# A change to a kernel

A Trainium2 kernel in Tile. Each change is traced through the code before it is run; then its result is given, and at the end why.

## The inputs

From the reference program:

~~~python
D_MODEL = 1024
BATCH = 1
SEQ = 1024
DEPTH = 1
DEC_BATCH = 8
DEC_SEQ = 8
PAST_LEN = 4096
PAGE_SIZE = 128
N_HEADS = 16
N_KV_HEADS = 4
HEAD_DIM = 64
Q_PER_KV = N_HEADS // N_KV_HEADS
ATTN_WIDTH = N_HEADS * HEAD_DIM
KV_WIDTH = N_KV_HEADS * HEAD_DIM
WINDOW = 128
BLOCK = 128
SSM_WIDTH = D_MODEL // 2
SSM_GROUP = 16
SSM_GROUPS = SSM_WIDTH // SSM_GROUP
SSM_STATE = 64
DT_MIN = 1e-3
DT_MAX = 1e-1
D_FF = 2816
IN_WIDTH = ATTN_WIDTH + 2 * KV_WIDTH + SSM_WIDTH + 2 * D_MODEL
SPLIT_POINTS = (
    ATTN_WIDTH,
    ATTN_WIDTH + KV_WIDTH,
    ATTN_WIDTH + 2 * KV_WIDTH,
    ATTN_WIDTH + 2 * KV_WIDTH + SSM_WIDTH,
    ATTN_WIDTH + 2 * KV_WIDTH + SSM_WIDTH + D_MODEL,
)
RMS_EPS = 1e-6
NEG_BIG = -1e30
kernel_name = 'hybrid_swa_sink_s5_macaron_step'
~~~

The reference program's inputs, by name, type and shape:

~~~text
x_prompt: float32 [1, 1024, 1024]
x_sample: float32 [8, 8, 1024]
cache_k_win: float32 [1, 8, 128, 4, 64]
cache_v_win: float32 [1, 8, 128, 4, 64]
state_ssm_re: float32 [1, 8, 32, 64]
state_ssm_im: float32 [1, 8, 32, 64]
ffn_a_norm: float32 [1, 1024]
ffn_a_gate: float32 [1, 1024, 2816]
ffn_a_up: float32 [1, 1024, 2816]
ffn_a_down: float32 [1, 2816, 1024]
mix_norm: float32 [1, 1024]
w_in: float32 [1, 1024, 4096]
attn_sinks: float32 [1, 16]
ssm_lambda_re: float32 [1, 32, 64]
ssm_lambda_im: float32 [1, 32, 64]
ssm_log_dt: float32 [1, 32]
ssm_b_re: float32 [1, 32, 64, 16]
ssm_b_im: float32 [1, 32, 64, 16]
ssm_c_re: float32 [1, 32, 16, 64]
ssm_c_im: float32 [1, 32, 16, 64]
ssm_d: float32 [1, 512]
glu_a: float32 [1, 512, 1024]
glu_b: float32 [1, 512, 1024]
w_out: float32 [1, 1024, 1024]
ffn_b_norm: float32 [1, 1024]
ffn_b_gate: float32 [1, 1024, 2816]
ffn_b_up: float32 [1, 1024, 2816]
ffn_b_down: float32 [1, 2816, 1024]
final_norm: float32 [1024]
~~~

## The kernel

This version passes the check below. Parts that the changes do not touch are left out, as marked.

~~~python
import math
from contextlib import ExitStack
import concourse.bass as bass
import concourse.tile as tile
from concourse import mybir
F32 = mybir.dt.float32
F32R = mybir.dt.float32r
AF = mybir.ActivationFunctionType
OP = mybir.AluOpType
D = 1024
KC = 8
QC = 272
HC = 2 * QC
CH = {0: (0, 384), 1: (384, 384), 2: (768, 320), 10: (0, QC), 11: (QC, QC), 12: (2 * QC, QC), 13: (3 * QC, QC)}
CP, CQ = (0, 1, 2), (10, 11, 12, 13)
NFF = 22
T = 1088
NB = 43
NG = 32
PI2 = 2.0 * math.pi
C14 = round(PI2 * 2 ** 14) / 2 ** 14
MAG = 1.5 * 2 ** 23
M14 = 1.5 * 2 ** 9
EULER = 2.7182817459106445
ECORR = 1.0 - math.log(2.7182817459106445)
PIC = 3.1415925
SINP = (-0.16666666663888147, 0.00833333276964552, -0.00019841086748891826, 2.7536476959619314e-06, -2.408051997348688e-08)
COSP = (-0.4999999999987348, 0.04166666662974876, -0.0013888887143655312, 2.4801285575157165e-05, -2.7533740469382463e-07,
        2.002749730920881e-09)
C_ID, C_SW, C_IO, C_SG, C_NS, C_PM, C_N1 = 0, 128, 256, 384, 385, 386, 388
M_P, M_SC, M_SN, M_SEL, C_N2 = 0, 384, 512, 1024, 1088
NEG = -8e30
def constants():
    import numpy as np
    p = np.arange(128)
    c1 = np.zeros((128, C_N1), np.float32)
    c1[:, C_ID:C_ID + 128] = np.eye(128)
    c1[p, C_SW + (p + 64) % 128] = 1.0
    c1[:, C_IO:C_IO + 128] = np.arange(128)
    c1[:, C_SG] = np.where(p < 64, -1.0, 1.0)
    c1[:, C_NS] = -c1[:, C_SG]
    par = (p // 16) % 2
    c1[:, C_PM] = par == 0
    c1[:, C_PM + 1] = par == 1
    c2 = np.zeros((128, C_N2), np.float32)
    x = np.arange(384)
    c2[:, M_P:M_P + 384] = np.where((x >= p[:, None]) & (x <= p[:, None] + 128), 0.0, NEG)
    t = p % 8
    c2[:, M_SC:M_SC + 128] = np.where(p[None, :] >= t[:, None], 0.0, NEG)
    b, bb, j = np.meshgrid(np.arange(8), np.arange(8), np.arange(8), indexing="ij")
    ok = (b == bb)[None] & (j[None] <= t[:, None, None, None])
    c2[:, M_SN:M_SN + 512] = np.where(ok, 0.0, NEG).reshape(128, 512)
    g, pr, tt = p // 32, (p // 8) % 2, p % 8
    c2[p, M_SEL + g * 16 + pr * 8 + tt] = 1.0
    return c1, c2
class Kern:
    def __init__(s, ctx, tc, a, o):
        s.ctx, s.tc, s.nc, s.a, s.o = ctx, tc, tc.nc, a, o
        E = ctx.enter_context
        s.cst = E(tc.tile_pool(name="cst", bufs=1))
        s.per = E(tc.tile_pool(name="per", bufs=1))
        s.psum = E(tc.tile_pool(name="psum", bufs=1, space=bass.MemoryType.PSUM))
        s.dram = E(tc.tile_pool(name="dram", bufs=1, space=bass.MemoryType.DRAM))
        E(tc.manual_schedule())
        s.hh, s.hl = {}, {}
# ... lines 66 to 71 stand in the diff
    def bank(s, tag, name):
        return s.psum.tile([128, 512], F32, tag=tag, bufs={"d": 3, "a": 2, "b": 2, "m": 1}[tag], name=name)
    def B(s, shape, name, dt=F32R):
        return s.per.tile(shape, dt, tag="B", bufs=NB, name=name)
    def t(s, name, n=408):
        return s.per.tile([128, n], F32, tag="t", bufs=6, name=name)
    def sm(s, shape, name, dt=F32):
        return s.per.tile(shape, dt, tag="s", bufs=5, name=name)
    def small(s, shape, name, bufs=1):
        return s.per.tile(shape, F32, tag="sm_" + name, bufs=bufs, name=name)
    def dr(s, shape, name):
        return s.dram.tile(shape, F32, name=name)
    def split(s, raw, hi, lo, eng=None):
        s.nc.scalar.activation(hi, raw, AF.Copy)
        (eng or s.nc.vector).tensor_sub(lo, raw, hi.bitcast(F32))
    def mm3(s, ps, ops, every=8, more=False):
        n = 3 * len(ops)
        i = 0
        for wh, wl, xh, xl in ops:
            for w, x in ((wh, xh), (wh, xl), (wl, xh)):
                s.nc.tensor.matmul(ps, w, x, start=i == 0 and not more, stop=i == n - 1, skip_group_check=more)
                i += 1
                if i % every == 0 and i < n:
# ... lines 95 to 107 stand in the diff
    def consts(s):
        nc = s.nc
        s.c1 = s.cst.tile([128, C_N1], F32, name="c1")
        nc.scalar.dma_start(s.c1[:, C_ID:C_ID + 128], s.a["c1"][:, C_ID:C_ID + 128])
        one = s.cst.tile([128, 1], F32, name="one")
        nc.vector.memset(one, 0.0)
        nc.scalar.activation(one, one, AF.Silu)
        s.id = s.c1[:, C_ID:C_ID + 128]
        s.sgn = s.c1[:, C_SG:C_SG + 1]
        s.gains = s.cst.tile([128, 4, KC], F32, name="gains")
        s.grow = s.sm([32, 128], "grow")
        for i, n in enumerate(("ffn_a_norm", "mix_norm", "ffn_b_norm", "final_norm")):
            g = s.a[n] if n == "final_norm" else s.a[n][0]
            nc.scalar.dma_start(s.grow[8 * i:8 * i + 8, :], g.rearrange("(k p) -> k p", p=128))
        s.mhalf = s.cst.tile([128, 5], F32, name="mhalf")
        nc.vector.memset(s.mhalf, -0.5)
        s.ones = s.cst.tile([128, 1], F32, name="ones")
        nc.vector.memset(s.ones, 1.0)
    def rstd_of(s, c, ms, ph):
        r = s.small([128, 3], "rstd", 2)
        s.nc.gpsimd.tensor_tensor(r, ms, s.mhalf[:, 0:3], op=OP.pow)
        return r
    def spread(s, c, r, ph):
        ps = s.bank("m", f"rbc{ph}_{c}")
        for i, m in s.tiles_of(c):
            s.nc.tensor.transpose(ps[:, i * 128:i * 128 + m], r[:m, i:i + 1].to_broadcast([m, 128]), s.id[:m, :m])
        return ps
    def h_of(s, c, k, rbc, g, eng=None):
        o, n = CH[c]
        if k not in s.hh:
            s.hh[k], s.hl[k] = s.B([128, T], f"hh{k}"), s.B([128, T], f"hl{k}")
        t = s.t(f"hraw{g}_{c}_{k}")
        s.nc.vector.scalar_tensor_tensor(t[:, :n], s.x[k][:, o:o + n], s.gains[:, g, k:k + 1], rbc[:, :n], op0=OP.mult, op1=OP.mult)
        s.split(t[:, :n], s.hh[k][:, o:o + n], s.hl[k][:, o:o + n], eng or s.nc.gpsimd)
    def hsplit(s, sub, op, raw, eng):
        hi, lo = s.B([128, 4, QC], f"{op}h{sub}"), s.B([128, 4, QC], f"{op}l{sub}")
        s.split(raw, hi, lo, eng)
        s.hop[sub, op] = hi, lo
    def hop_steps(s, sub, R):
        V = s.nc.vector
        t = {}
        def get(k):
            return t[k] if k in t else R[k]
        def sum(n, a, b, into):
            def f():
                x = s.B([128, 4, QC], f"{n}raw{sub}", F32) if into is None else get(into)
                V.tensor_sub(x, get(a), get(b))
                t[n] = x
            return f
        def hi(n, k):
            def f():
                s.hop[sub, n] = s.B([128, 4, QC], f"{n}h{sub}"), s.B([128, 4, QC], f"{n}l{sub}")
                s.nc.scalar.activation(s.hop[sub, n][0], get(k), AF.Copy)
            return f
        def lo(n, k):
            def f():
                V.tensor_sub(s.hop[sub, n][1], get(k), s.hop[sub, n][0].bitcast(F32))
                s.hopl.add((sub, n))
            return f
        return [sum("t1", (1, 0), (0, 0), (0, 0)), sum("t2", (1, 1), "t1", None), hi("t2", "t2"), sum("t3", (1, 1), (1, 0), (1, 0)),
                lo("t2", "t2"), hi("t1", "t1"), sum("t4", (0, 1), "t2", "t2"), lo("t1", "t1"), hi("t3", "t3"), hi("t4", "t4"), lo("t3", "t3"),
                lo("t4", "t4")]
    def need_op(s, sub, op):
        while (sub, op) not in s.hop or op[0] == "t" and (sub, op) not in s.hopl:
            if s.pending:
                s.pop()
            else:
                s.low.pop(0)()
        return s.hop[sub, op]
    def quarters(s, sub):
        return {(e, i): s.B([128, 4, QC], f"raw{e}{i}_{sub}", F32) for e in range(2) for i in range(2)}
    def normed(s, c):
        sub, e = divmod(c - 10, 2)
        o = CH[c][0]
        if e == 0:
            s.R = s.quarters(sub)
        R = s.R
        def raw(k, rbc):
            s.nc.vector.scalar_tensor_tensor(R[e, k // 4][:, k % 4, :], s.x[k][:, o:o + QC], s.gains[:, 2, k:k + 1], rbc[:, :QC], op0=OP.mult, op1=OP.mult)
        s.pending += s.norm_steps(c, "o", 2, raw)
        if sub and e:
            def spill():
                s.x_spill()
                s.x = {}
# ... lines 192 to 198 stand in the diff
        xt, w, wr = {}, {}, {}
        def load(i):
            m = 128 if i < 8 else 64
            t = s.B([128, D], f"xt{i}", F32)
            src = s.a["x_prompt"][0, i * 128:(i + 1) * 128, :] if i < 8 else s.a["x_sample"].rearrange("b t d -> (b t) d")
            nc.sync.dma_start(t[:m], src)
            xt[i] = t, m
        def wload(j):
            st = {}
            for n in ("gate", "up"):
                s.wtile(s.a[f"ffn_a_{n}"][0, :, j * 128:(j + 1) * 128], f"{n}c{j}", st, n)
                wr[j, n] = st[n]
                w[j, n] = s.B([128, KC, 128], f"{n}c{j}h"), s.B([128, KC, 128], f"{n}c{j}l")
        def whi(j, n, i):
            q = slice(4 * i, 4 * i + 4)
            A.activation(w[j, n][0][:, q], wr[j, n][:, q], AF.Copy)
        def wlo(j, n, i):
            q = slice(4 * i, 4 * i + 4)
            V.tensor_sub(w[j, n][1][:, q], wr[j, n][:, q], w[j, n][0][:, q].bitcast(F32))
        for i in range(3):
            load(i)
        wload(0)
        load(3)
        load(4)
        wload(1)
        for i in range(5, 9):
            load(i)
        nc.sync.dma_start(s.c1[:, C_SW:], s.a["c1"][:, C_SW:])
        X = [s.B([128, 2, HC], f"x0_{q}", F32) for q in range(4)]
        Y = {}
        ssq = [s.small([128, 2, 4], f"sqx{i}") for i in range(3)]
        ms = [s.small([128, 4], f"msx{i}") for i in range(3)]
        grp = {i: (0, i) if i < 3 else (1, i - 3) if i < 5 else (2, i - 5) for i in range(9)}
        for q in range(3):
            V.memset(ssq[q], 0.5)
        def stats(i):
            t, m = xt[i]
            q, n = grp[i]
            j1, j2 = s.sm([128, 512], f"junk{i}"), s.sm([128, 512], f"junka{i}")
            V.scalar_tensor_tensor(j1[:m], t[:m, 0:512], 1.0, t[:m, 0:512], op0=OP.mult, op1=OP.mult, accum_out=ssq[q][:m, 0, n:n + 1])
            A.activation(j2[:m], t[:m, 512:1024], AF.Square, accum_out=ssq[q][:m, 1, n:n + 1])
        def rstd(q):
            V.tensor_add(ms[q], ssq[q][:, 0, :], ssq[q][:, 1, :])
            V.tensor_scalar(ms[q], ms[q], 1.0 / D, 1e-6, op0=OP.mult, op1=OP.add)
            P.tensor_tensor(ms[q], ms[q], s.mhalf[:, 0:4], op=OP.pow)
        def tr(ps, c, i, k):
            t, m = xt[i]
            TE.transpose(ps[:, c:c + m], t[:m, k * 128:(k + 1) * 128], s.id[:m, :m])
        T0 = {(0, 0): 0, (0, 1): 2, (1, 0): 4, (1, 1): 6}
        rb, R, bt = {}, {}, {}
        def bc(sub, e):
            i0 = T0[sub, e]
            ps = s.bank("m", f"rbp{sub}{e}")
            for i in range(i0, min(i0 + 3, 9)):
                q, n = grp[i]
                m = xt[i][1]
                TE.transpose(ps[:, (i - i0) * 128:(i - i0) * 128 + m], ms[q][:m, n:n + 1].to_broadcast([m, 128]), s.id[:m, :m])
            o = sub * HC + e * QC - i0 * 128
            rb[sub, e] = ps[:, o:o + QC]
        def raw(sub, e, k):
            if (sub, e, k // 4) not in R:
                R[sub, e, k // 4] = s.B([128, 4, QC], f"raw{e}{k // 4}_{sub}", F32) if sub == 0 else Y[e, k // 4]
            r = R[sub, e, k // 4]
            x = X[k // 2][:, k % 2, e * QC:(e + 1) * QC] if sub == 0 else r[:, k % 4, :]
            V.scalar_tensor_tensor(r[:, k % 4, :], x, s.gains[:, 0, k:k + 1], rb[sub, e], op0=OP.mult, op1=OP.mult)
        def hilo(sub, e, k, n, lo):
            op = f"b{k // 4 + 1}{e + 1}"
            if (sub, op) not in s.hop:
                s.hop[sub, op] = s.B([128, 4, QC], f"{op}h{sub}"), s.B([128, 4, QC], f"{op}l{sub}")
            h, l = (t[:, k % 4:k % 4 + n, :] for t in s.hop[sub, op])
            r = R[sub, e, k // 4][:, k % 4:k % 4 + n, :]
            if lo:
                V.tensor_sub(l, r, h.bitcast(F32))
            else:
                A.activation(h, r, AF.Copy)
        def spill(sub, q):
            d = s.xd
            if sub == 0:
                nc.sync.dma_start(d[2 * q:2 * q + 2, :, 0:HC].rearrange("k p t -> p k t"), X[q])
            else:
                e, i = divmod(q, 2)
                nc.sync.dma_start(d[4 * i:4 * i + 4, :, HC + e * QC:HC + (e + 1) * QC].rearrange("k p t -> p k t"), Y[e, i])
        def xcopy(k, c0, ps, eng):
            n = ps.shape[1]
            while n:
# ... lines 284 to 327 left out
        def hstep(sub, i):
            if sub not in hs:
                hs[sub] = s.hop_steps(sub, {(e, i): R[sub, e, i] for e in range(2) for i in range(2)})
# ... lines 331 to 334 left out
        def put(p, k, f, *args):
            todo.setdefault((p, k), []).append(lambda: f(*args))
        def puts(where, steps):
            steps = list(steps)
            for p, k, n in where:
                for _ in range(n):
                    put(p, k, *steps.pop(0))
            assert not steps
        def feed(sub, e):
            r, h, l = [(raw, sub, e, k) for k in range(KC)], [(hilo, sub, e, 2 * k, 2, False) for k in range(4)], [(hilo, sub, e, 2 * k, 2, True) for k in range(4)]
            return [r[0], r[1], h[0], r[2], r[3], l[0], h[1], r[4], r[5], l[1], h[2], r[6], r[7], l[2], h[3], l[3]]
        raw(0, 0, 0)
        hilo(0, 0, 0, 1, False)
        wlo(0, "gate", 0)
        hilo(0, 0, 0, 1, True)
        wlo(0, "up", 0)
        raw(0, 0, 1)
        for k in range(1, KC):
            put(0, k - 1, hilo, 0, 0, k, 1, False)
            if k + 1 < KC:
                put(0, k - 1, raw, 0, 0, k + 1)
            put(0, k - 1, hilo, 0, 0, k, 1, True)
        puts([(0, 1, 1), (0, 2, 1), (0, 5, 1), (0, 6, 1), (1, 0, 1), (1, 1, 1)], [(whi, j, n, i) for j, i in ((0, 1), (1, 0), (1, 1)) for n in ("gate", "up")])
        puts([(0, 2, 1), (0, 3, 1), (0, 6, 1), (0, 7, 1), (1, 2, 1), (1, 3, 1)], [(wlo, j, n, i) for j, i in ((0, 1), (1, 0), (1, 1)) for n in ("gate", "up")])
        puts([(0, 2, 1), (0, 3, 1), (0, 4, 1), (0, 5, 1)], [(tr34, h) for h in (3, 0, 1, 2)])
        puts([(0, 6, 1), (0, 7, 1)], [(xc34, k) for k in (6, 7)])
        puts([(0, 7, 1), (1, 0, 1), (1, 1, 1)], [(stats, 3), (stats, 4), (rstd, 1)])
        puts([(1, k, 1) for k in range(6)], [(xc34, k) for k in range(6)])
        put(1, 4, bc, 0, 1)
        puts([(1, 5, 3), (1, 6, 4), (1, 7, 3), (2, 0, 2), (2, 1, 2), (2, 2, 1), (2, 3, 1)], feed(0, 1))
        puts([(2, q, 1) for q in range(4)], [(spill, 0, q) for q in range(4)])
        for k in range(KC):
            put(2, k, tr5, k)
            put(2 + (k + 1) // 8, (k + 1) % 8, xc5, k)
        puts([(2, 5, 2), (3, 1, 2)], [(spill, 1, q) for q in (0, 2, 1, 3)])
        puts([(2, 4, 1), (2, 5, 1), (2, 6, 1), (2, 7, 1), (3, 0, 1)], [(stats, i) for i in range(5, 9)] + [(rstd, 2)])
        puts([(2, 3, 1), (2, 5, 1), (2, 6, 1), (4, 2, 1), (4, 5, 2), (5, 1, 1), (5, 3, 1), (5, 4, 2), (6, 1, 1), (6, 4, 1)], [(hstep, 0, i) for i in range(12)])
        put(3, 2, bc, 1, 0)
        puts([(3, 4, 3), (3, 5, 4), (3, 6, 3), (3, 7, 4), (4, 0, 1), (4, 1, 1)], feed(1, 0))
        put(4, 0, g.load)
        put(4, 1, bc, 1, 1)
        puts([(4, 3, 3), (4, 4, 4), (4, 6, 3), (5, 0, 4), (5, 2, 2)], feed(1, 1))
        puts([(6, 0, 1), (6, 2, 1), (6, 3, 1), (6, 5, 1), (7, 0, 1), (7, 2, 1)], [(hstep, 1, i) for i in range(6)])
        puts([(6, 6, 1), (6, 7, 1), (7, 1, 1), (7, 3, 1), (7, 4, 1), (7, 6, 1), (7, 7, 1)], [(nextp,)] * 7)
        s.pending += [lambda i=i: hstep(1, i) for i in (7, 6, 8, 10, 9, 11)]
        def before(p, k):
            for f in todo.get((p, k), ()):
                f()
        for _ in s.plain("a", w, hid, before):
            pass
        for _ in prep:
            pass
    def sq_add(s, c, m, ph):
        nc = s.nc
        o, n = CH[c]
        if m == 0:
            s.sq[c] = s.t(f"sqsum{ph}_{c}")
            nc.scalar.activation(s.sq[c][:, :n], s.x[m][:, o:o + n], AF.Square)
            return
        t = s.t(f"sqt{ph}_{c}_{m}")
        nc.scalar.activation(t[:, :n], s.x[m][:, o:o + n], AF.Square)
        s.sq_flush()
        s.sqp = c, n, t
    def sq_flush(s):
        if s.sqp:
            c, n, t = s.sqp
            s.nc.vector.tensor_add(s.sq[c][:, :n], s.sq[c][:, :n], t[:, :n])
            s.sqp = None
    def norm_steps(s, c, ph, g, raw=None):
        nc = s.nc
        st = {}
        sq = s.sq[c]
        def one():
            ps = s.bank("m", f"ssp{ph}_{c}")
            for i, m in s.tiles_of(c):
                nc.tensor.matmul(ps[:m, i:i + 1], sq[:, i * 128:i * 128 + m], s.ones, start=True, stop=True)
            ms = s.small([128, 3], "ms", 2)
            for i, m in s.tiles_of(c):
                if m < 128:
                    nc.vector.memset(ms[:, i:i + 1], 1.0)
                nc.vector.tensor_scalar(ms[:m, i:i + 1], ps[:m, i:i + 1], 1.0 / D, 1e-6, op0=OP.mult, op1=OP.add)
            st["r"] = s.rstd_of(c, ms, ph)
        def two():
            st["rbc"] = s.spread(c, st["r"], ph)
        def h(k):
# ... lines 420 to 426 stand in the diff
    def wtile(s, src, name, st, key):
        r = s.B([128, KC, 128], "r" + name, F32)
        s.nc.sync.dma_start(r, src.rearrange("(k p) f -> p k f", p=128))
        st[key] = r
    def wsplit(s, st, key, shape, name, eng=None):
        hi, lo = s.B(shape, name + "h"), s.B(shape, name + "l")
        s.split(st[key], hi, lo, eng)
        st[key] = hi, lo
    def hops(s, w, c, w2=None):
        o, n = CH[c]
        h, l = w
# ... lines 438 to 447 stand in the diff
                        for ps, n in ((pg, "gate"), (pu, "up")):
                            wh, wl = (t[:, k, :] for t in w[j, n])
                            for i, (l, r) in enumerate(((wh, xh), (wl, xh), (wh, xl))):
# ... lines 451 to 457 stand in the diff
                    h = hid[j][:, o:o + QC]
                    s.nc.scalar.activation(h, pg[:, :QC], AF.Silu)
                    s.nc.vector.tensor_mul(h, h, pu[:, :QC])
                    if e:
                        s.nc.gpsimd.dma_start(s.hd[j, :, sub * HC:(sub + 1) * HC], hid[j][:, sub * HC:(sub + 1) * HC])
                    p += 1
            del s.hop[sub, "b12"]
    def plain_unit(s, ph):
        w, wr, hid = {}, {}, {}
        class U:
            long = True
            def load(u):
                s.hop, s.hopl = {}, set()
                u.more(0)
            def more(u, j):
                st = {}
                for n in ("gate", "up"):
                    s.wtile(s.a[f"ffn_{ph}_{n}"][0, :, j * 128:(j + 1) * 128], f"{n}c{ph}{j}", st, n)
                    wr[j, n] = st[n]
            def split(u, j, n, i):
                if not i:
                    w[j, n] = s.B([128, KC, 128], f"{n}c{ph}{j}h"), s.B([128, KC, 128], f"{n}c{ph}{j}l")
                q = slice(4 * i, 4 * i + 4)
                h, l = w[j, n]
                s.split(wr[j, n][:, q], h[:, q], l[:, q])
            def prep(u):
                for i in range(2):
# ... lines 485 to 501 stand in the diff
        steps = []
        for n in range(N):
            steps += [("P1", n)] + ([("D", n - 1)] if n else []) + [(k, n) for k in ("P6", "P5", "P27")]
        steps.append(("D", N - 1))
        made = {"P1": ("a11",), "D": ("a22", "s4"), "P6": ("s2",), "P5": ("s1",), "P27": ("s3", "a12")}
        def load(n):
            if n >= N:
                return
            j = units[n][0][0]
            st_ = {}
            for w in ("gate", "up"):
                s.wtile(s.a[f"ffn_{ph}_{w}"][0, :, j * 128:(j + 1) * 128], f"{w}{ph}{j}_{n}", st_, w)
            raw[n] = st_["gate"], st_["up"]
        def sums(kind, n):
            g, u = raw[n][:2]
            if kind == "P6":
                s1 = s.sm([128, 4, 128], f"s1{ph}{n}")
                V.tensor_add(s1, u[:, 0:4], u[:, 4:8])
                V.tensor_sub(u[:, 0:4], g[:, 0:4], u[:, 0:4])
                V.tensor_sub(g[:, 0:4], s1, g[:, 0:4])
                raw[n] = g, u, s1
            if kind == "D":
                V.tensor_sub(g[:, 4:8], g[:, 4:8], g[:, 0:4])
        def source(name, n):
            g, u = raw[n][:2]
            return {"a11": g[:, 0:4], "s2": g[:, 0:4], "a12": g[:, 4:8], "s4": g[:, 4:8], "s3": u[:, 0:4], "a22": u[:, 4:8],
                    "s1": raw[n][2] if len(raw[n]) > 2 else None}[name]
        def tasks(i):
            out = []
            if 0 <= i < len(steps):
                k2, n2 = steps[i]
                for name in made[k2]:
                    def hi(name=name, n=n2):
                        w = s.B([128, 2, 4, 128], f"{name}{ph}{n}")
                        A.activation(w[:, 0], source(name, n), AF.Copy)
                        ops[n, name] = w
                    def lo(name=name, n=n2):
                        w = ops[n, name]
                        V.tensor_sub(w[:, 1], source(name, n), w[:, 0].bitcast(F32))
                    out += [hi, lo]
            if i + 1 < len(steps):
                kind, n = steps[i + 1]
                if kind in ("P6", "D"):
                    out.append(lambda: sums(kind, n))
            return out
        def prod(ps, n, a, sub, b, more):
            w = ops[n, a]
            bh, bl = s.need_op(sub, b)
            yield from s.mm3(ps[:, :QC], [(w[:, 0, k, :], w[:, 1, k, :], bh[:, k, :], bl[:, k, :]) for k in range(4)], 6, more)
        def half(j, sub):
            if j not in hid:
                hid[j] = s.B([128, T], f"hid{ph}{j}", F32)
            o = sub * HC
            return hid[j][:, o:o + QC], hid[j][:, o + QC:o + HC]
        def p1(n, e):
            j, sub = units[n][e]
            x = s.bank("ab"[n % 2], f"X{ph}{j}_{sub}")
            h1, h2 = half(j, sub)
            st[n, e] = d = {"X": x, "h1": h1, "h2": h2}
            yield from prod(x, n, "a11", sub, "b11", False)
            A.activation(h1, x[:, :QC], AF.Copy)
            yield
        def p6(n, e):
            j, sub = units[n][e]
            d = st[n, e]
            yield from prod(d["X"], n, "s2", sub, "t2", True)
            d["u"] = s.t(f"u{ph}{j}_{sub}")[:, :QC]
            A.activation(d["u"], d["X"][:, :QC], AF.Copy)
            yield
        def p5(n, e):
            j, sub = units[n][e]
            d = st[n, e]
            d["V"] = s.bank("d", f"V{ph}{j}_{sub}")
            yield from prod(d["V"], n, "s1", sub, "t1", False)
            yield
        def p2(n, e):
            j, sub = units[n][e]
            d = st[n, e]
            y = s.bank("d", f"Y{ph}{j}_{sub}")
            yield from prod(y, n, "a12", sub, "b21", False)
# ... lines 582 to 584 left out
        def p7(n, e):
            j, sub = units[n][e]
# ... lines 587 to 591 left out
        def p4(n, e):
            j, sub = units[n][e]
# ... lines 594 to 597 left out
        def p3(n, e):
            j, sub = units[n][e]
# ... lines 600 to 607 left out
        class U:
            long = True
            def load(u):
                load(0)
# ... lines 612 to 616 left out
            def main(u):
                s.hop_live = True
                for i, (kind, n) in enumerate(steps):
                    if kind == "P1":
                        load(n + 1)
                    es = range(len(units[n]))
                    if kind in ("P1", "P6", "P5"):
                        parts = [{"P1": p1, "P6": p6, "P5": p5}[kind](n, e) for e in es]
                    elif kind == "P27":
# ... lines 626 to 631 left out
                    for p in parts:
                        for _ in p:
                            done += 1
                            while fs and len(fs) > (total - done) * 2:
                                fs.pop(0)()
                            if fs:
                                fs.pop(0)()
                            yield None if n < N - 1 else "load" if kind in ("P1", "P6") or i < len(steps) - 3 else "open"
# ... lines 640 to 646 left out
    def d_unit(s, ph, js, last=None):
        nc = s.nc
        stt = {}
        class U:
            st = stt
            def load(u):
# ... lines 653 to 672 left out
            def one(u, m, c):
# ... lines 674 to 681 left out
            def main(u):
                if last is None:
                    order = [(0, 0), (0, 1), (1, 0), (1, 1), (0, 2), (1, 2)] + [(m, c) for m in range(2, KC) for c in range(3)]
                    for i, (m, c) in enumerate(order):
                        yield from u.one(m, c)
# ... lines 687 to 689 left out
                for c in range(3):
                    for m in range(KC):
                        yield from u.one(m, c)
# ... lines 693 to 695 left out
                    s.pending += s.norm_steps(c, *last)
        return U()
    def last_unit(s, ph, js):
# ... lines 699 to 703 left out
        def main():
# ... lines 705 to 716 left out
            for i in range(9):
# ... lines 718 to 721 left out
                two = s.small([128, 2], "ssq2", 2)
                for hf in range(2):
# ... lines 724 to 728 left out
                    A.activation(jk[:m], x[:m, sl], AF.Square, accum_out=two[:m, hf:hf + 1])
                    if hf == 0 and i:
                        out(i - 1)
                    if hf:
                        rstd(i, m, two)
                    yield
            out(8)
        def rstd(i, m, two):
            ms, rs[i] = s.small([128, 1], "msf", 2), s.small([128, 1], "rf", 2)
            V.tensor_add(ms[:m], two[:m, 0:1], two[:m, 1:2])
# ... lines 739 to 750 left out
    def ssm_setup(s):
# ... lines 752 to 758 left out
        def P():
            return prm[:, free.pop(0), :]
# ... lines 761 to 767 left out
        with nc.allow_non_contiguous_dma(reason="one value per channel"):
# ... lines 769 to 990 left out
    def load_u(s):
        s.U = []
        for j in range(4):
# ... lines 994 to 996 left out
            s.U.append(u)
# ... lines 998 to 1028 left out
    def ssm_core(s):
# ... lines 1030 to 1032 left out
        batches, tabs, load = s.batches, s.tabs, s.tab_load
# ... lines 1034 to 1085 left out
        for i in range(len(batches) + 1):
            if i + 2 < len(batches):
                load(i + 2)
# ... lines 1089 to 1091 left out
            while not (fe and be):
# ... lines 1093 to 1126 left out
    def u_unit(s, ms):
        nc = s.nc
        st = {}
        class U:
            def load(u):
# ... lines 1132 to 1163 left out
    def kv_unit(s):
        nc = s.nc
        st = {}
        class U:
            def load(u):
# ... lines 1169 to 1194 left out
    def col_unit(s, col, name, evac, end=None):
        st = {}
        class U:
            def load(u):
# ... lines 1199 to 1335 left out
    def attn_pv(s):
        p = s.pc
        if p:
            while not all(s.tgc.get(f, 0) > p[4] // 3 for f in (2 * p[3], 2 * p[3] + 1)):
# ... lines 1340 to 1489 left out
    def y_load(s):
        s.yr = []
        for k in range(4):
# ... lines 1493 to 1495 left out
            s.yr.append(y)
    def y_split(s):
        s.yh, s.yl = [], []
        for k in range(4):
# ... lines 1500 to 1505 left out
            s.yh.append(hi)
            s.yl.append(lo)
            yield
    def glu_unit(s, m):
        nc = s.nc
        V, A = nc.vector, nc.scalar
        st = {}
        class U:
            def load(u):
                r = s.B([128, 2, 4, 128], f"rglu{m}", F32)
                for i, n in enumerate(("glu_a", "glu_b")):
                    nc.sync.dma_start(r[:, i], s.a[n][0, :, m * 128:(m + 1) * 128].rearrange("(k p) f -> p k f", p=128))
                st[0] = r
                st["ts"], st["m1"] = s.B([128, T], f"tsl{m}", F32), s.B([128, T], f"m1l{m}", F32)
                nc.sync.dma_start(st["ts"], s.tsd[m])
                nc.sync.dma_start(st["m1"], s.m1d[m])
            def prep(u):
                s.wsplit(st, 0, [128, 2, 4, 128], f"wglu{m}")
                g3 = st["m1"][:, D:T].rearrange("p (b t) -> p b t", t=8)
                V.scalar_tensor_tensor(g3, g3, 1.0, s.sat[:, :, m, :], op0=OP.add, op1=OP.mult)
                yield
            def main(u):
                wh, wl = st[0]
                if m % 2 == 0:
                    for i in range(2):
                        s.mh[i, m // 2] = tuple(s.B([128, 2, HC], f"m{p}{i}_{m}") for p in "hl")
                for c in CQ:
                    o, n = CH[c]
                    pb, pa = s.bank("b", f"glb{m}_{c}"), s.bank("a", f"gla{m}_{c}")
                    r = s.t(f"glr{m}_{c}")
                    for i, ps in ((1, pb), (0, pa)):
                        yield from s.mm3(ps[:, :n], [(wh[:, i, k, :], wl[:, i, k, :], s.yh[k][:, o:o + n], s.yl[k][:, o:o + n]) for k in range(4)], 6)
                        if i:
                            A.activation(r[:, :n], ps[:, :n], AF.Tanh, scale=0.5)
                        yield
                    V.scalar_tensor_tensor(r[:, :n], r[:, :n], 1.0, pa[:, :n], op0=OP.add, op1=OP.mult)
                    V.scalar_tensor_tensor(r[:, :n], st["ts"][:, o:o + n], 1.0, r[:, :n], op0=OP.add, op1=OP.mult)
                    V.scalar_tensor_tensor(r[:, :n], r[:, :n], 0.5, st["m1"][:, o:o + n], op0=OP.mult, op1=OP.add)
                    s.split(r[:, :n], *s.merged(m, c))
        return U()
    def merged(s, m, c):
        o = (c - 10) % 2 * QC
        return [t[:, m % 2, o:o + QC] for t in s.mh[(c - 10) // 2, m // 2]]
    def x_reload(s):
        for k in range(KC):
            s.x_load(k)
    def x_load(s, k):
        s.x[k] = s.B([128, T], f"xr{k}", F32)
        s.nc.sync.dma_start(s.x[k], s.xd[k])
    def need_x(s, k):
        for i in range(min(k + 4, KC)):
            if i not in s.x:
                s.x_load(i)
        return s.x[k]
    def x_spill(s):
        for k in range(KC):
            s.nc.sync.dma_start(s.xd[k], s.x[k])
    def wo_unit(s, ms, last=None):
        nc = s.nc
        st = {}
        class U:
            def load(u):
                for m in ms:
                    s.wtile(s.a["w_out"][0, :, m * 128:(m + 1) * 128], f"wo{m}", st, m)
            def prep(u):
                for m in ms:
                    s.wsplit(st, m, [128, KC, 128], f"wo{m}")
                    yield
            def main(u):
                for c in CQ:
                    o, n = CH[c]
                    for m in ms:
                        ps = s.bank("d", f"pso{m}_{c}")
                        wh, wl = st[m]
                        yield from s.mm3(ps[:, :n], [(wh[:, k, :], wl[:, k, :], *s.merged(k, c)) for k in range(KC)])
                        xs = s.x[m][:, o:o + n]
                        nc.vector.scalar_tensor_tensor(xs, ps[:, :n], 0.5, xs, op0=OP.mult, op1=OP.add)
                        s.sq_add(c, m, "o")
                        yield
                    s.sq_flush()
                    if last:
                        last(c)
        return U()
    def tick(s):
# ... lines 1590 to 1600 stand in the diff
            while s.acc >= 1.0:
                s.acc -= 1.0
                if next(s.side, "end") == "end":
                    s.side = None
                    break
    def drain_side(s):
        if s.side is not None:
            for _ in s.side:
                pass
            s.side = None
    def run_units(s, units):
        units = list(units)
        N = len(units)
        loaded = set()
        def load(i):
            if i < N and i not in loaded:
                loaded.add(i)
                units[i].load()
        for i, u in enumerate(units):
            free = not getattr(u, "long", False)
            p = None
            for step, tok in enumerate(u.main()):
                free = free or tok == "open"
                if tok == "load":
                    load(i + 1)
                if free:
                    if p is None:
                        load(i + 1)
                        if not any(getattr(v, "long", False) for v in units[i:i + 2]):
                            load(i + 2)
                        p = units[i + 1].prep() if i + 1 < N else iter(())
                    elif step >= 2:
                        next(p, None)
                s.tick()
            for _ in p:
                pass
            if hasattr(u, "end"):
                u.end()
    def ffn_units(s, ph, last):
        s.hid = {}
        cuts = (0, 2, 5, 8, 11, 14, 17, 19, 22)
        out = [s.g_stage(ph)]
        if ph == "b":
            out.insert(0, s.plain_unit(ph))
        js = [tuple(range(a, b)) for a, b in zip(cuts, cuts[1:])]
        out += [s.d_unit(ph, j) for j in js[:-1]]
        out.append(s.d_unit(ph, js[-1], last) if last else s.last_unit(ph, js[-1]))
        return out
def at(u, before=None, after=None):
    if before:
        main = u.main
        def run():
            before()
            yield from main()
        u.main = run
    if after:
        u.end = after
    return u
def body(ctx, tc, a, o):
    s = Kern(ctx, tc, a, o)
    s.consts()
    s.ud, s.xd, s.kvd = s.dr([512, 8, 136], "ud"), s.dr([KC, 128, T], "xd"), s.dr([T, 512], "kvd")
    s.tsd, s.m1d = s.dr([KC, 128, T], "tsd"), s.dr([KC, 128, T], "m1d")
    s.hd = s.dr([NFF, 128, T], "hd")
    s.hready = 0
    s.x, s.mh = {}, {}
    def makeh(c):
        while s.hready < c + 1:
            s.pop()
    s.makeh = makeh
    def side(gen, rate, lead=0.0):
        def f():
            s.drain_side()
            s.side, s.rate, s.acc = gen(), rate, -lead
            if lead:
                next(s.side)
        return f
    units = s.ffn_units("a", ("f", 1))
    at(units[0], before=side(s.ssm_setup, 0.36, 12.0))
    def mix_begin():
# ... lines 1681 to 1683 left out
    at(units[-1], before=mix_begin)
    def mix_first():
        s.poprate = 2.0
    units += [at(s.u_unit((0, 1)), before=mix_first), s.u_unit((2, 3)), at(s.kv_unit(), before=side(s.ssm_core, 1.1))]
    gs = [s.gs_unit(m) for m in range(KC)]
    units += gs[:3]
# ... lines 1690 to 1696 left out
    units += q[:2]
    for g in range(4):
# ... lines 1699 to 1710 left out
        units += blk
# ... lines 1712 to 1716 left out
    units += glu
    units += [s.wo_unit((m,)) for m in range(5)]
    units.append(s.wo_unit((5, 6, 7), s.normed))
    units += s.ffn_units("b", None)
    s.start(units[0])
    s.run_units(units)
# ... lines 1723 to 1729 left out
def kernel(**inputs):
# ... lines 1731 to 1740 left out
    for i, shape in enumerate(_OUTS):
        outs.append(nc.dram_tensor(f"out_{i}_dram", shape, F32, kind="ExternalOutput").ap())
# ... lines 1743 to 1746 left out
~~~

## The check

Each version is built for the chip and then run in the instruction-level simulator with its race detector on. The run must end, and the outputs must be finite and agree with the reference within bounds. A version can fail by a data race, a semaphore race, a deadlock, NaN or inf, wrong values, a read of memory that it has not written, or a refusal by the build. The simulator fills memory that was never written with NaN and refuses most reads of bytes that still belong to an earlier tile. Tile gives a tile its slot at its first write; tiles of one tag take their slots in the order in which the code first writes them, while other ready work may be reordered; a deadlock over slots is found when the kernel is built. The race detector takes semaphore waits and drains, with what follows from them, as order. Queue order serves between TensorE's matmuls and transposes, except in the row-tile case below; on another engine it does not order a compute instruction's write after an earlier compute instruction's read, whatever the distance. It also counts as data races, when nothing orders them, two engines on one PSUM bank and 32-partition quadrant, reads included; two matmuls from different row tiles of one tiling mode into one bank and quadrant; and two Pool instructions in which different Q7 cores both read or both write the same 16 partitions, the cores being counted from each operand's start partition. A wait on an engine's compute instruction covers its earlier compute instructions. Most reads of SBUF or PSUM bytes last written under another tensor's name are refused, padding included.

## Change 1, to the kernel above

~~~diff
--- before.py
+++ after.py
@@ -66,6 +66,7 @@
         s.pending, s.low, s.nl = [], [], 0.0
         s.sq, s.sqp = {}, None
         s.side = None
+        s.nplain = {"a": 2, "b": 1}
         s.np, s.poprate = 0.0, 1.0
         s.rate = 0.0
         s.acc = 0.0
@@ -95,13 +96,17 @@
                     yield
     def pop(s, n=1):
         for _ in range(n):
-            if s.pending:
-                s.pending.pop(0)()
+            f = s.pending.pop(0) if s.pending else None
+            if f:
+                f()
+            elif s.low:
+                s.nl += 0.5
+                if s.nl >= 1.0:
+                    s.nl -= 1.0
+                    s.low.pop(0)()
     def flush(s):
-        while s.pending:
-            s.pending.pop(0)()
-        while s.low:
-            s.low.pop(0)()
+        while s.pending or s.low:
+            s.pop()
     def tiles_of(s, c):
         n = CH[c][1]
         return [(i, min(128, n - i * 128)) for i in range((n + 127) // 128)]
@@ -192,7 +197,7 @@
             s.pending.append(spill)
         s.pending += [lambda: s.hsplit(sub, f"b1{e + 1}", R[e, 0], s.nc.vector), lambda: s.hsplit(sub, f"b2{e + 1}", R[e, 1], s.nc.vector)]
         if e:
-            s.low += s.hop_steps(sub, R)
+            s.pending.append(lambda: s.low.extend(s.hop_steps(sub, R)))
     def start(s, g):
         nc = s.nc
         V, A, TE, P = nc.vector, nc.scalar, nc.tensor, nc.gpsimd
@@ -420,7 +425,8 @@
             s.h_of(c, k, st["rbc"], g)
             if k == KC - 1:
                 s.hready = c + 1
-        pre = [lambda: None] * 3 + [one] + [lambda: None] * 2 + [two]
+        n1, n2 = (10, 4) if raw else (3, 2)
+        pre = [None] * n1 + [one] + [None] * n2 + [two]
         if raw:
             return pre + [lambda k=k: raw(k, st["rbc"]) for k in range(KC)]
         return pre + [lambda k=k: h(k) for k in range(KC)]
@@ -438,10 +444,11 @@
         return [(h[:, k, :], l[:, k, :], s.hh[k][:, o:o + n], s.hl[k][:, o:o + n]) for k in range(KC)]
     def plain(s, ph, w, hid, before=None):
         TE = s.nc.tensor
+        nj = s.nplain[ph]
         p = 0
         for sub in range(2):
             for e in range(2):
-                for j in range(2):
+                for j in range(nj):
                     pg, pu = (s.bank("ab"[p % 2], f"{x}c{ph}{j}_{sub}{e}") for x in "gu")
                     for k in range(KC):
                         xh, xl = (t[:, k % 4, :] for t in s.need_op(sub, f"b{k // 4 + 1}{e + 1}"))
@@ -451,7 +458,7 @@
                                 TE.matmul(ps[:, :QC], l, r, start=k == 0 and i == 0, stop=k == KC - 1 and i == 2)
                         if before:
                             before(p, k)
-                        yield None if p < 5 else "load" if p < 6 else "open"
+                        yield None if p < 4 * nj - 3 else "load" if p < 4 * nj - 2 else "open"
                     if j not in hid:
                         hid[j] = s.B([128, T], f"hidc{ph}{j}", F32)
                     o = sub * HC + e * QC
@@ -485,17 +492,18 @@
                     for n in ("gate", "up"):
                         u.split(0, n, i)
                         yield
+                if s.nplain[ph] > 1:
+                    u.more(1)
             def main(u):
-                u.more(1)
                 def before(p, k):
-                    if p == 0 and k in (4, 5, 6, 7):
+                    if p == 0 and k > 3 and s.nplain[ph] > 1:
                         u.split(1, ("gate", "up")[k % 2], k // 2 - 2)
                 yield from s.plain(ph, w, hid, before)
         return U()
     def g_stage(s, ph):
         nc = s.nc
         V, A, P = nc.vector, nc.scalar, nc.gpsimd
-        units = [[(j, 0), (j, 1)] for j in range(2, NFF)]
+        units = [[(j, 0), (j, 1)] for j in range(s.nplain[ph], NFF)]
         N = len(units)
         raw, ops, st, hid = {}, {}, {}, {}
         LEAD = 3
@@ -1590,11 +1598,6 @@
         s.np += s.poprate
         while s.np >= 1.0:
             s.np -= 1.0
-            if not s.pending and s.low:
-                s.nl += 0.25
-                if s.nl >= 1.0:
-                    s.nl -= 1.0
-                    s.low.pop(0)()
             s.pop()
         if s.side is not None:
             s.acc += s.rate
~~~

### Trace

1. Hunks in order.
 - `s.nplain = {"a": 2, "b": 1}`: how many FFN columns take the plain path, per phase.
 - `pop`/`flush`: a `None` entry, or an empty `pending`, now advances `s.low` at half rate.
 - `normed`: the append of `hop_steps` to `low` is deferred through `pending` (tag "B", `s.hop`).
 - `norm_steps`: `None` fillers, 10 and 4 when `raw` is given; moves the bank "m" steps.
 - `plain`: `nj` columns, and token thresholds in `nj`; banks "a" and "b".
 - `plain_unit`: `more(1)` moves into `prep` and is conditional, as is the split of column 1.
 - `g_stage`: units start at `nplain`.
 - `tick`: the 0.25-rate drain of `low` is removed.

2. Is every FFN column still produced once? Phase a: `nplain` is 2, plain does 0 and 1, and `g_stage` does `range(2, 22)`, as before. Phase b: plain does column 0 and `g_stage` has units 1..21, so N = 21. `hd[0]` comes from plain's `nc.gpsimd.dma_start(s.hd[j, ...` for sub 0 and 1 (under `if e`). `hd[1]` moves to the g stage; its store lies among left-out lines, which index by `units[n][e]` as for every other j. The first `d_unit`, js (0, 1), comes after the g stage. No column is lost.

3. Do the tokens still work? With nj = 2: `p < 5` None, `p < 6` load, else open, the old values. With nj = 1: p = 0 None, p = 1 "load", p = 2, 3 "open". In `run_units` "load" calls the g unit's `load`, so `raw[0]` exists before "open" makes `p = units[i + 1].prep()`. Sixteen open steps follow, and `for _ in p` runs any rest, so `p` is not None there. Closed.

4. Are phase b's weights for column 0 written before use? `load` calls `more(0)`, which fills `wr[0, n]`; `prep` runs `split(0, n, i)` for i = 0, 1, with both tiles made at i = 0. Column 1 is referenced nowhere: `more(1)` and the split both test `nplain > 1`. `w[j, n]` in plain is read only for j = 0. Phase a does not use `plain_unit`; `start` calls `s.plain("a", ...)` with its own w for 0 and 1, and p up to 7 for `todo`.

5. Banks: plain b takes pairs a, b, a, b for p = 0..3. The g stage starts with "a" for n = 0, two tiles against 2 bufs, and ends at n = 20 on "a". Those slots wait on readers earlier in the code (SiLU and multiply of p = 2). No circular wait shows.

6. Does `None` break a consumer? `pop` takes the entry, calls it if truthy, else may advance `low`. `flush` loops through `pop` until both lists are empty; half rate still ends. `makeh` and `need_op` go through `s.pop()`. No printed line calls an entry of `pending` directly any more; left-out lines cannot be judged. In phase a `low` is empty, so a `None` does nothing, like the old empty lambda.

7. Can `need_op` find both lists empty? For "b" ops `hsplit` is in `pending`. For "t" ops the extend lambda follows both `hsplit` calls, so once `pending` is drained `low` holds all 12 steps or has run them. `plain_unit.load` resets `s.hop`; it is reached from `wo_unit((4,))` via `load(i + 2)`, since neither that unit nor the next is `long`. That precedes `normed(10)` and every `hsplit`. Closed.

8. Does deferral let `hop_steps` overwrite operands too soon? Step 1 writes t1 into R[0, 0]. `hsplit` of b11, b21 (c = 10) and b12, b22 (c = 11) all sit before the extend entry, so raw values are written and read first. The lambda's `R` is local to its `normed` call, so `s.R` being replaced at c = 12 does not matter. Tile adds the waits.

9. Sum of squares: `norm_steps` captures `s.sq[c]`, and "one" now comes as the 11th entry. Four sqsum tiles already live together from `wo_unit((0,))`, leaving two "t" slots for sqt tiles. Plain takes no "t" tile and p6's `u` comes after `need_op` has forced c = 13 through. Bank "m" and "ms"/"rstd" stay in `pending` order; `low` uses none of them.

10. Tag "B" (43 slots): the question is whether early `low` steps exceed it. `wo_unit((5, 6, 7))` makes 3 × 3 = 9 steps per c, 36 in all. At the printed poprate 2.0 (later settings may be left out) c = 10 gets 18 pops during c = 11: fillers, "one", "two" and two raws. Live then: x 8, mh 16, wo 6, plain weights 4 to 6, R 1, so at most 37.

11. During c = 13: x 8, mh[1, *] 8, wo 6, w 4, R 4, b 8 = 38. By the end 54 pops have run against 26 + 27 = 53 for c = 10 and 11, so `low` has hardly started while mh lives. At rate 1.0 less is live.

12. In plain: 14 fillers of c = 12 run 7 `low` steps; live sub 0 then is b 8, three sources (R[0,0], R[1,0], t2raw), t2 h/l, t1 h = 14. The 14 of c = 13 finish it: 14, since b12 of sub 0 is last read in p = 1. At c = 13's raws: x 8, w 4, hid 1, sub 0 14, sub 1 R 4 and b 4, g raws 2, a11, s2 and s1 3, at most 40. The spill then frees 8; b12 and b22 add 4, sub 1's steps a few more: at most about 40.

13. At the g stage: 28 persistent operand tiles once sub 1's remaining steps are done, raws 4, hid 2, ops 5 or 6: about 40. P6 forces t2, P5 forces t1, in the order of `hop_steps`. The spilled x tiles are reloaded by later code.

14. Weighing. The riskiest new access is the in-place t1 write into R[0, 0] from `low`, closed by `s.pending.append(lambda: s.low.extend(...))` standing after the `hsplit` entries. The remaining risk is a slot deadlock on "B" if a left-out line raises `poprate`, or a left-out direct use of `pending`. The printed lines point to a version that builds and gives the same values.

Verdict before the run: it passes the check (chance of passing: 81 in 100).

### Result

The version passed the check. It also gave the right result on a Trainium2 chip.

## Why change 1 passed

A near version read memory that it had not written, or went out of bounds:

~~~text
RuntimeError: Attempt to read data for sbuf tensor raw10_0_16435 (id: 1473) accessed memory that's potentially conflicting with
  - m1l7_15286 (line 76, 
~~~

From that version to this one:

~~~diff
--- before.py
+++ after.py
@@ -198,5 +198,5 @@
         s.pending += [lambda: s.hsplit(sub, f"b1{e + 1}", R[e, 0], s.nc.vector), lambda: s.hsplit(sub, f"b2{e + 1}", R[e, 1], s.nc.vector)]
         if e:
-            s.low += s.hop_steps(sub, R)
+            s.pending.append(lambda: s.low.extend(s.hop_steps(sub, R)))
     def start(s, g):
         nc = s.nc
~~~

The place most easily broken is the moment at which `low` receives the steps of `hop_steps`. With the new `pop`, a `None` entry at the head of `pending` runs `s.low.pop(0)()` at half rate. In the near version, `s.low += s.hop_steps(sub, R)` fills `low` as soon as `normed` is called for e = 1, while the fillers, "one", "two" and the eight `raw` calls for that quarter still stand in `pending`. The first step, `sum("t1", (1, 0), (0, 0), (0, 0))`, reads `R[1, 0]`, whose tile is named `raw10_{sub}`.

A filler could therefore run that read before `raw(k, ...)` had written the tile. The message fits: the read of `raw10_0` meets bytes that belonged to `m1l7`, an earlier tile of tag "B".

In this version `s.pending.append(lambda: s.low.extend(s.hop_steps(sub, R)))` stands after the raws and both `hsplit` entries, so no step exists before its sources are written. The old kernel was protected elsewhere: `tick` drained `low` only under `if not s.pending and s.low`, and `pop` ran `pending` alone. The rule comes from the stated check and the message: most reads of bytes that still belong to an earlier tile are refused.

The trace in hindsight. Step 8 decided it: the deferred append puts every raw write and `hsplit` before the first t step. It framed the risk as overwriting too soon; the message shows the read of an unwritten `raw10_0`, which the same order closes.

Step 10's "two raws" is right, since 18 pops cover 10 fillers, "one", 4 fillers, "two" and 2 raws. Step 11's "26 + 27 = 53" also holds: 16 + 8 + 2, plus the extend entry.

Steps 2, 6 and 14 name left-out lines; the totals of steps 10 to 13 rest partly on no left-out line changing the printed `poprate` 2.0. The pass settles the doubt about a slot deadlock on "B".

To carry over. When idle entries of one work queue begin to drive a second queue, check that the second queue receives its steps only after the entries that write their sources have run.
